# Weight-remainder subtraction for one of the four stream slots moved from Vector to GpSimd, with a ready semaphore per slot

A Trainium2 kernel in raw Bass, reviewed for correctness before it was run.

## The reference

~~~python
import jax, jax.numpy as jnp
from jax import lax
import numpy as np
D_MODEL = 2048
BATCH = 1
SEQ = 256
DEPTH = 1
MIX_WIDTH = D_MODEL
MLA_WIDTH = D_MODEL // 2
HGRN_WIDTH = MIX_WIDTH - MLA_WIDTH
MLA_HEADS = 8
MLA_V_DIM = MLA_WIDTH // MLA_HEADS
MLA_NOPE_DIM = 128
MLA_ROPE_DIM = 64
MLA_Q_RANK = D_MODEL // 4
MLA_KV_RANK = D_MODEL // 8
ROPE_BASE = 10000.0
Q_BLOCK = 128
HGRN_HEADS = 8
HGRN_KEY_DIM = 128
HGRN_VAL_DIM = HGRN_WIDTH // HGRN_HEADS
HGRN_QK_WIDTH = HGRN_HEADS * HGRN_KEY_DIM
HGRN_CHUNK = 64
D_FF = 4 * D_MODEL
NORM_EPS = 1e-6
N_MOD = 6
IN_WIDTH = MLA_Q_RANK + MLA_KV_RANK + MLA_ROPE_DIM + 3 * HGRN_QK_WIDTH + 2 * HGRN_WIDTH
def _in_proj_offsets():
    widths = (MLA_Q_RANK, MLA_KV_RANK, MLA_ROPE_DIM, HGRN_QK_WIDTH, HGRN_QK_WIDTH,
              HGRN_QK_WIDTH, HGRN_WIDTH, HGRN_WIDTH)
    return [int(o) for o in np.cumsum(widths)[:-1]]
def _rmsnorm(x, g):
    xf = x.astype(jnp.float32)
    y = xf * lax.rsqrt(jnp.mean(xf * xf, axis=-1, keepdims=True) + NORM_EPS)
    return (y * g.astype(jnp.float32)).astype(x.dtype)
def _rope_angles(positions):
    half = MLA_ROPE_DIM // 2
    inv_freq = ROPE_BASE ** (-jnp.arange(half, dtype=jnp.float32) / half)
    ang = positions.astype(jnp.float32)[..., None] * inv_freq
    return jnp.cos(ang), jnp.sin(ang)
def _apply_rope(x, cos, sin):
    x1, x2 = jnp.split(x.astype(jnp.float32), 2, axis=-1)
    return jnp.concatenate([x1 * cos - x2 * sin, x1 * sin + x2 * cos], axis=-1).astype(x.dtype)
def _mla(q_lat, kv_lat, k_rope, cos, sin, q_norm_g, kv_norm_g, w_uq, w_ukv):
    B, S, _ = q_lat.shape
    H = MLA_HEADS
    q = (_rmsnorm(q_lat, q_norm_g) @ w_uq).reshape(B, S, H, MLA_NOPE_DIM + MLA_ROPE_DIM)
    q_nope = q[..., :MLA_NOPE_DIM]
    q_rope = _apply_rope(q[..., MLA_NOPE_DIM:], cos[:, :, None, :], sin[:, :, None, :])
    kv = (_rmsnorm(kv_lat, kv_norm_g) @ w_ukv).reshape(B, S, H, MLA_NOPE_DIM + MLA_V_DIM)
    k_nope, v = kv[..., :MLA_NOPE_DIM], kv[..., MLA_NOPE_DIM:]
    k_rope = _apply_rope(k_rope, cos, sin)
    scale = (MLA_NOPE_DIM + MLA_ROPE_DIM) ** -0.5
    nb = S // Q_BLOCK
    def to_blocks(t):
        return t.reshape(B, nb, Q_BLOCK, *t.shape[2:]).swapaxes(0, 1)
    def attend(blk):
        qn, qr = blk
        s = (jnp.einsum('bqhd,bkhd->bhqk', qn, k_nope)
             + jnp.einsum('bqhr,bkr->bhqk', qr, k_rope))
        p = jax.nn.softmax(s.astype(jnp.float32) * scale, axis=-1).astype(v.dtype)
        return jnp.einsum('bhqk,bkhd->bqhd', p, v)
    o = lax.map(attend, (to_blocks(q_nope), to_blocks(q_rope)))
    return o.swapaxes(0, 1).reshape(B, S, H * MLA_V_DIM)
def _gla_chunkwise(q, k, v, log_f):
    B, S, H, Dk = q.shape
    Dv = v.shape[-1]
    n = S // HGRN_CHUNK
    def to_chunks(t):
        return t.reshape(B, n, HGRN_CHUNK, H, t.shape[-1]).transpose(1, 0, 3, 2, 4)
    qc, kc, vc = to_chunks(q), to_chunks(k), to_chunks(v)
    bc = jnp.cumsum(to_chunks(log_f), axis=3)
    mask = jnp.tril(jnp.ones((HGRN_CHUNK, HGRN_CHUNK), dtype=bool))[None, None, :, :, None]
    def step(state, inp):
        q_, k_, v_, b_ = inp
        rel = jnp.where(mask, b_[:, :, :, None, :] - b_[:, :, None, :, :], -jnp.inf)
        a = jnp.einsum('bhtd,bhsd,bhtsd->bhts', q_, k_, jnp.exp(rel))
        o = (jnp.einsum('bhts,bhse->bhte', a, v_)
             + jnp.einsum('bhtd,bhde->bhte', q_ * jnp.exp(b_), state))
        b_last = b_[:, :, -1:, :]
        state = (state * jnp.exp(b_last)[:, :, 0, :, None]
                 + jnp.einsum('bhsd,bhse->bhde', k_ * jnp.exp(b_last - b_), v_))
        return state, o
    state0 = jnp.zeros((B, H, Dk, Dv), jnp.float32)
    _, o = lax.scan(step, state0, (qc, kc, vc, bc))
    return o.transpose(1, 0, 3, 2, 4).reshape(B, S, H, Dv)
def _hgrn2_direction(q, f_logit, v, lb):
    f = lb + (1.0 - lb) * jax.nn.sigmoid(f_logit.astype(jnp.float32))
    return _gla_chunkwise(q.astype(jnp.float32), 1.0 - f, v.astype(jnp.float32), jnp.log(f))
def _lower_bound(lb_logits, layer):
    p = jax.nn.softmax(lb_logits.astype(jnp.float32), axis=0)
    return jnp.cumsum(p, axis=0)[layer].reshape(HGRN_HEADS, HGRN_KEY_DIM)
def _hgrn2_bidir(hq, f_fwd, f_bwd, hi, hg, lb_fwd, lb_bwd, norm_g):
    B, S, _ = hq.shape
    q = hq.reshape(B, S, HGRN_HEADS, HGRN_KEY_DIM)
    ff = f_fwd.reshape(B, S, HGRN_HEADS, HGRN_KEY_DIM)
    fb = f_bwd.reshape(B, S, HGRN_HEADS, HGRN_KEY_DIM)
    v = hi.reshape(B, S, HGRN_HEADS, HGRN_VAL_DIM)
    o_fwd = _hgrn2_direction(q, ff, v, lb_fwd)
    o_bwd = jnp.flip(_hgrn2_direction(jnp.flip(q, 1), jnp.flip(fb, 1), jnp.flip(v, 1), lb_bwd), 1)
    o = _rmsnorm(o_fwd + o_bwd, norm_g).reshape(B, S, HGRN_WIDTH)
    return (o * jax.nn.silu(hg.astype(jnp.float32))).astype(hq.dtype)
def first_inputs(seed: int = 0) -> dict:
    key = jax.random.key(seed)
    ks = jax.random.split(key, 24)
    f32 = jnp.float32
    def nrm(k, shape, fan_in, s=1.0):
        return jax.random.normal(k, shape, f32) * (s * fan_in ** -0.5)
    def gain(k, shape):
        return 1.0 + 0.05 * jax.random.normal(k, shape, f32)
    offs = jax.random.randint(ks[2], (BATCH, 1), 0, 1024, dtype=jnp.int32)
    positions = (jnp.arange(SEQ, dtype=jnp.int32)[None, :] + offs).astype(jnp.int32)
    return {
        "x": jax.random.normal(ks[0], (BATCH, SEQ, D_MODEL), f32),
        "c": jax.random.normal(ks[1], (BATCH, D_MODEL), f32),
        "positions": positions,
        "w_mod": nrm(ks[3], (DEPTH, D_MODEL, N_MOD * D_MODEL), D_MODEL, 0.5),
        "b_mod": 0.01 * jax.random.normal(ks[4], (DEPTH, N_MOD * D_MODEL), f32),
        "pre_mix_g": gain(ks[5], (DEPTH, D_MODEL)),
        "post_mix_g": gain(ks[6], (DEPTH, D_MODEL)),
        "pre_mlp_g": gain(ks[7], (DEPTH, D_MODEL)),
        "post_mlp_g": gain(ks[8], (DEPTH, D_MODEL)),
        "w_in": nrm(ks[9], (DEPTH, D_MODEL, IN_WIDTH), D_MODEL),
        "q_norm_g": gain(ks[10], (DEPTH, MLA_Q_RANK)),
        "kv_norm_g": gain(ks[11], (DEPTH, MLA_KV_RANK)),
        "w_uq": nrm(ks[12], (DEPTH, MLA_Q_RANK, MLA_HEADS * (MLA_NOPE_DIM + MLA_ROPE_DIM)), MLA_Q_RANK),
        "w_ukv": nrm(ks[13], (DEPTH, MLA_KV_RANK, MLA_HEADS * (MLA_NOPE_DIM + MLA_V_DIM)), MLA_KV_RANK),
        "hgrn_norm_g": gain(ks[14], (DEPTH, HGRN_VAL_DIM)),
        "hgrn_lb_logits_fwd": 0.1 * jax.random.normal(ks[15], (DEPTH + 1, HGRN_QK_WIDTH), f32),
        "hgrn_lb_logits_bwd": 0.1 * jax.random.normal(ks[16], (DEPTH + 1, HGRN_QK_WIDTH), f32),
        "w_out": nrm(ks[17], (DEPTH, MIX_WIDTH, D_MODEL), MIX_WIDTH),
        "w_up": nrm(ks[18], (DEPTH, D_MODEL, D_FF), D_MODEL),
        "w_down": nrm(ks[19], (DEPTH, D_FF, D_MODEL), D_FF),
    }
def first_block(x, c, positions, w_mod, b_mod, pre_mix_g, post_mix_g, pre_mlp_g, post_mlp_g,
              w_in, q_norm_g, kv_norm_g, w_uq, w_ukv, hgrn_norm_g, hgrn_lb_logits_fwd,
              hgrn_lb_logits_bwd, w_out, w_up, w_down):
    cos, sin = _rope_angles(positions)
    cond = jax.nn.silu(c)
    offsets = _in_proj_offsets()
    for layer in range(DEPTH):
        mod = (cond @ w_mod[layer] + b_mod[layer]).astype(x.dtype)
        shift_a, scale_a, gate_a, shift_m, scale_m, gate_m = [
            m[:, None, :] for m in jnp.split(mod, N_MOD, axis=-1)]
        h = _rmsnorm(x, pre_mix_g[layer]) * (1.0 + scale_a) + shift_a
        proj = h @ w_in[layer]
        q_lat, kv_lat, k_rope, hq, f_fwd, f_bwd, hi, hg = jnp.split(proj, offsets, axis=-1)
        attn_out = _mla(q_lat, kv_lat, k_rope, cos, sin, q_norm_g[layer], kv_norm_g[layer],
                        w_uq[layer], w_ukv[layer])
        rec_out = _hgrn2_bidir(hq, f_fwd, f_bwd, hi, hg,
                               _lower_bound(hgrn_lb_logits_fwd, layer),
                               _lower_bound(hgrn_lb_logits_bwd, layer), hgrn_norm_g[layer])
        mix = jnp.concatenate([attn_out, rec_out], axis=-1) @ w_out[layer]
        x = x + gate_a * _rmsnorm(mix, post_mix_g[layer])
        h = _rmsnorm(x, pre_mlp_g[layer]) * (1.0 + scale_m) + shift_m
        y = jnp.square(jax.nn.relu(h @ w_up[layer])) @ w_down[layer]
        x = x + gate_m * _rmsnorm(y, post_mlp_g[layer])
    return x
GRID_W = 64
WIN_R = 8
WIN_C = 16
ATTN_HEADS = 8
HEAD_DIM = 128
D_ATTN = ATTN_HEADS * HEAD_DIM
D_CONV = D_MODEL // 2
CONV_WIDTH = 31
CONV_PAD = CONV_WIDTH // 2
D_FF_2 = -(-8 * D_MODEL // (3 * 256)) * 256
EPS = 1e-6
IN_SPLITS = [D_ATTN, D_ATTN, D_ATTN, D_CONV, D_CONV, D_MODEL, D_MODEL]
N_IN = sum(IN_SPLITS)
def rms_norm(x, g):
    xf = x.astype(jnp.float32)
    y = xf * lax.rsqrt(jnp.mean(xf * xf, axis=-1, keepdims=True) + EPS) * g.astype(jnp.float32)
    return y.astype(x.dtype)
def layer_norm(x, g, b):
    xf = x.astype(jnp.float32)
    mu = jnp.mean(xf, axis=-1, keepdims=True)
    xc = xf - mu
    var = jnp.mean(xc * xc, axis=-1, keepdims=True)
    y = xc * lax.rsqrt(var + EPS) * g.astype(jnp.float32) + b.astype(jnp.float32)
    return y.astype(x.dtype)
def neighbourhood_attention(q, k, v, rpb):
    B, S, H, Dh = q.shape
    rows = S // GRID_W
    kr = min(WIN_R, rows)
    kc = min(WIN_C, GRID_W)
    qg = q.reshape(B, rows, GRID_W, H, Dh)
    kg = k.reshape(B, rows, GRID_W, H, Dh)
    vg = v.reshape(B, rows, GRID_W, H, Dh)
    col = jnp.arange(GRID_W)
    col_start = jnp.clip(col - kc // 2, 0, GRID_W - kc)
    col_idx = col_start[:, None] + jnp.arange(kc)[None, :]
    dc = col_idx - col[:, None]
    rpb_cols = rpb[:, :, dc + WIN_C - 1]
    scale = HEAD_DIM ** -0.5
    def one_row(r):
        r_start = jnp.clip(r - kr // 2, 0, rows - kr)
        kb = lax.dynamic_slice_in_dim(kg, r_start, kr, axis=1)
        vb = lax.dynamic_slice_in_dim(vg, r_start, kr, axis=1)
        kw = kb[:, :, col_idx]
        vw = vb[:, :, col_idx]
        qr = lax.dynamic_index_in_dim(qg, r, axis=1, keepdims=False)
        s = jnp.einsum('bwhd,biwjhd->bhwij', qr, kw).astype(jnp.float32) * scale
        dr = r_start + jnp.arange(kr) - r
        bias = jnp.transpose(rpb_cols[:, dr + WIN_R - 1], (0, 2, 1, 3))
        s = s + bias[None].astype(jnp.float32)
        p = jax.nn.softmax(s.reshape(B, H, GRID_W, kr * kc), axis=-1)
        p = p.reshape(B, H, GRID_W, kr, kc).astype(vw.dtype)
        return jnp.einsum('bhwij,biwjhd->bwhd', p, vw)
    out = lax.map(one_row, jnp.arange(rows))
    return jnp.transpose(out, (1, 0, 2, 3, 4)).reshape(B, S, H * Dh)
def conformer_conv(a, b, w_dw, b_dw, ln_g, ln_b, w_pw):
    z = a * jax.nn.sigmoid(b)
    z = lax.conv_general_dilated(
        z, w_dw[:, None, :].astype(z.dtype), window_strides=(1,),
        padding=[(CONV_PAD, CONV_PAD)],
        dimension_numbers=('NWC', 'WIO', 'NWC'),
        feature_group_count=z.shape[-1]) + b_dw
    z = layer_norm(z, ln_g, ln_b)
    z = jax.nn.silu(z)
    return z @ w_pw
def second_inputs(seed: int = 0) -> dict:
    key = jax.random.key(seed)
    ks = jax.random.split(key, 20)
    f32 = jnp.float32
    nrm = lambda k, shape, s: jax.random.normal(k, shape, f32) * s
    gain = lambda k, n: 1.0 + 0.05 * jax.random.normal(k, (DEPTH, n), f32)
    return {
        'x': jax.random.normal(ks[0], (BATCH, SEQ, D_MODEL), f32),
        'mix_pre_g': gain(ks[1], D_MODEL),
        'mix_post_g': gain(ks[2], D_MODEL),
        'w_in': nrm(ks[3], (DEPTH, D_MODEL, N_IN), D_MODEL ** -0.5),
        'rpb': nrm(ks[4], (DEPTH, ATTN_HEADS, 2 * WIN_R - 1, 2 * WIN_C - 1), 0.1),
        'w_attn_o': nrm(ks[5], (DEPTH, D_ATTN, D_MODEL), D_ATTN ** -0.5),
        'w_dw': nrm(ks[6], (DEPTH, CONV_WIDTH, D_CONV), CONV_WIDTH ** -0.5),
        'b_dw': nrm(ks[7], (DEPTH, D_CONV), 0.02),
        'conv_ln_g': gain(ks[8], D_CONV),
        'conv_ln_b': nrm(ks[9], (DEPTH, D_CONV), 0.02),
        'w_conv_o': nrm(ks[10], (DEPTH, D_CONV, D_MODEL), D_CONV ** -0.5),
        'w_out': nrm(ks[11], (DEPTH, D_MODEL, D_MODEL), D_MODEL ** -0.5),
        'ffn_pre_g': gain(ks[12], D_MODEL),
        'ffn_post_g': gain(ks[13], D_MODEL),
        'w_gate_up': nrm(ks[14], (DEPTH, D_MODEL, 2 * D_FF_2), D_MODEL ** -0.5),
        'w_down': nrm(ks[15], (DEPTH, D_FF_2, D_MODEL), D_FF_2 ** -0.5),
    }
def second_block(x, mix_pre_g, mix_post_g, w_in, rpb, w_attn_o, w_dw, b_dw,
              conv_ln_g, conv_ln_b, w_conv_o, w_out, ffn_pre_g, ffn_post_g,
              w_gate_up, w_down):
    B, S, D = x.shape
    split_pts = list(np.cumsum(IN_SPLITS)[:-1])
    h = x
    for l in range(DEPTH):
        u = rms_norm(h, mix_pre_g[l])
        proj = u @ w_in[l]
        q, k, v, ca, cb, ga, gb = jnp.split(proj, split_pts, axis=-1)
        q = q.reshape(B, S, ATTN_HEADS, HEAD_DIM)
        k = k.reshape(B, S, ATTN_HEADS, HEAD_DIM)
        v = v.reshape(B, S, ATTN_HEADS, HEAD_DIM)
        y_attn = neighbourhood_attention(q, k, v, rpb[l]) @ w_attn_o[l]
        y_conv = conformer_conv(ca, cb, w_dw[l], b_dw[l], conv_ln_g[l],
                                conv_ln_b[l], w_conv_o[l])
        merged = jax.nn.sigmoid(ga) * y_attn + jax.nn.sigmoid(gb) * y_conv
        h = h + rms_norm(merged @ w_out[l], mix_post_g[l])
        u = rms_norm(h, ffn_pre_g[l])
        gate, up = jnp.split(u @ w_gate_up[l], 2, axis=-1)
        f = (jax.nn.silu(gate) * up) @ w_down[l]
        h = h + rms_norm(f, ffn_post_g[l])
    return h
def setup_inputs(seed=0):
    out = dict(first_inputs(seed))
    for name, value in second_inputs(seed + 1).items():
        if name != "x":
            out[name + "_2"] = value
    return out
def reference(
    x, c, positions, w_mod, b_mod, pre_mix_g, post_mix_g, pre_mlp_g, post_mlp_g, w_in, q_norm_g,
    kv_norm_g, w_uq, w_ukv, hgrn_norm_g, hgrn_lb_logits_fwd, hgrn_lb_logits_bwd, w_out, w_up,
    w_down, mix_pre_g_2, mix_post_g_2, w_in_2, rpb_2, w_attn_o_2, w_dw_2, b_dw_2, conv_ln_g_2,
    conv_ln_b_2, w_conv_o_2, w_out_2, ffn_pre_g_2, ffn_post_g_2, w_gate_up_2, w_down_2,
):
    x = first_block(
        x, c, positions, w_mod, b_mod, pre_mix_g, post_mix_g, pre_mlp_g, post_mlp_g, w_in,
        q_norm_g, kv_norm_g, w_uq, w_ukv, hgrn_norm_g, hgrn_lb_logits_fwd, hgrn_lb_logits_bwd,
        w_out, w_up, w_down,
    )
    return second_block(
        x, mix_pre_g_2, mix_post_g_2, w_in_2, rpb_2, w_attn_o_2, w_dw_2, b_dw_2, conv_ln_g_2,
        conv_ln_b_2, w_conv_o_2, w_out_2, ffn_pre_g_2, ffn_post_g_2, w_gate_up_2, w_down_2,
    )
_drawn_inputs = setup_inputs
def setup_inputs(seed=0):
    import zlib
    import numpy as np
    out = dict(_drawn_inputs(seed))
    spreads = {}
    factors = {'post_mix_g': 2.77,
     'pre_mlp_g': 2.831,
     'post_mlp_g': 2.819,
     'q_norm_g': 8.0,
     'kv_norm_g': 5.683,
     'hgrn_norm_g': 12.739,
     'hgrn_lb_logits_fwd': 3.093,
     'hgrn_lb_logits_bwd': 3.414,
     'rpb_2': 2.677,
     'conv_ln_b_2': 3.74,
     'b_dw_2': 2.782}
    for name, (base, spread) in spreads.items():
        noise = np.random.default_rng([zlib.crc32(name.encode()), seed]).standard_normal(out[name].shape)
        drawn = base * np.exp(spread * noise) if base else spread * noise
        out[name] = __import__('jax').numpy.asarray(drawn.astype(out[name].dtype))
    for name, factor in factors.items():
        out[name] = (out[name] * factor).astype(out[name].dtype)
    return out
~~~

## The kernel before

This version passed the check below.

Parts that the change does not touch are left out, as marked.

~~~python
from contextlib import ExitStack
import numpy as np
import concourse.bass as bass
from concourse import mybir
F32 = mybir.dt.float32
F32R = mybir.dt.float32r
I32 = mybir.dt.int32
U8 = mybir.dt.uint8
ALU = mybir.AluOpType
ACT = mybir.ActivationFunctionType
AX = mybir.AxisListType
P = 128
T = 256
D = 2048
DT = D // P
HEADS = 8
KT = 4
CW = 256
NK = 2
NW = 512
SLOTS = 4
MW = 1024
SECTION_PIECES = 2 * DT
MOD_SLOTS = 4
EPS = 1e-6
Q_RANK, KV_RANK, ROPE = 512, 256, 64
D_FF, D_FF2 = 8192, 5632
N_MOD = 6
MLA_SCALE = 192 ** -0.5
NA_SCALE = 128 ** -0.5
GRID_W, WIN_C, WIN_R, GRID_ROWS = 64, 16, 8, 4
RPB_H, RPB_W = 2 * WIN_R - 1, 2 * WIN_C - 1
TAPS = 31
PAD = TAPS // 2
LEVELS = [1, 2, 4, 8, 16, 32, 64]
N_STEPS = 2 * len(LEVELS)
ROUND_TAPS = 10, 4, 17
TWO_PI = 2 * np.pi
VECTORS = [("c", 16), ("b_mod", 96), ("pre_mix_g", 16), ("post_mix_g", 16), ("pre_mlp_g", 16),
# ... lines 40 to 47 left out
N_COLUMNS = _at
V_TILES = -(-N_COLUMNS // P)
C_IDENT, C_FLIP, C_RT, C_WIN, C_FREQ, C_HEAD = 0, 128, 256, 320, 384, 385
C_COLS = 385 + 2 * HEADS
def constants():
# ... lines 53 to 62 left out
    c[:, C_WIN:C_WIN + GRID_W] = np.where(np.tile(outside, (2, 1)), -1e30, 0.0)
    freq = np.float32(10000.0) ** (-np.arange(half, dtype=np.float32) / np.float32(half))
    c[ROPE:, C_FREQ] = np.tile(freq, 2)
# ... lines 66 to 74 left out
EXTRA = {"plain": 0, "relu2": 3, "add": 1, "gated": 1, "gated_add": 2, "gate": 1, "up": 3, "tokens": 0}
class Linear:
    def __init__(self, w, act, row_tile=0, row_tiles=DT, col0=0, width=CW, tiles=(0, P), out=None,
                 kind="plain", step=CW, tmp=None):
        self.w, self.act, self.row_tile, self.row_tiles = w, act, row_tile, row_tiles
# ... lines 80 to 87 left out
class Phase:
    def __init__(self, name, iters, body, side=None):
        self.name, self.iters, self.body, self.side = name, iters, body, side
        self.chunks = [(b, k0, kn) for b, (lin, _, _) in enumerate(body) for k0, kn in lin.chunks]
        self.n_chunks = len(self.chunks)
        self.n_panels = len(body)
        self.slot_uses = [sum(j % SLOTS == s for j in range(self.n_chunks)) for s in range(SLOTS)]
def plan_sides(phases):
    pieces = products = 0
    for ph in phases:
        if ph.side:
# ... lines 99 to 101 left out
            products += ph.side.pieces * ph.side.rows * ph.iters
def plan(phases, uses):
    chunks, uses, panels, extras = 0, list(uses), 0, 0
    last = [None] * SLOTS
# ... lines 106 to 118 left out
def build(nc, d, out):
    ctx = ExitStack()
    with ctx:
        at = [-(-nc.sbuf_base // 32) * 32]
        SBUF_END = nc.sbuf_usable_end
# ... lines 124 to 131 left out
        def sem(name):
            return ctx.enter_context(nc.semaphore(name))
# ... lines 134 to 159 left out
        ps = ctx.enter_context(nc.psum_tensor("ps", [P, 8, 512], F32))
# ... lines 161 to 229 left out
        down = [lin(d["w_down"][0], ff1, row_tile=h * ff_half, row_tiles=ff_half, out=ym1,
                    kind="add" if h else "plain", tmp=tmp1) for h in range(2)]
        in_2 = lin(d["w_in_2"][0], acts, out=pr2)
        att_o = lin(d["w_attn_o_2"][0], heads_2, row_tiles=8, out=gate2[:, 0:16, :], kind="gated", tmp=tmp2)
        conv_o = lin(d["w_conv_o_2"][0], acts[:, 8:16], row_tiles=8, out=gate2[:, 0:16, :],
                     kind="gated_add", tmp=tmp2)
        out_2 = lin(d["w_out_2"][0], acts, out=y2)
        gate_l = lin(d["w_gate_up_2"][0], acts, out=None, kind="gate", tmp=tmp3)
        up_l = lin(d["w_gate_up_2"][0], acts, col0=ug, out=ff2, kind="up", tmp=tmp3)
        down2 = lin(d["w_down_2"][0], ff2, row_tiles=D_FF2 // P, width=NW, step=NW, out=y_tok, kind="tokens")
        phases = plan([
            Phase("in_h", 8, [(in_h, 0, 2), (in_h, 1, 2)], Side(2, 2, 8)),
            Phase("in_m", 1, [(in_h, 16, 0), (in_h, 17, 0), (in_h, 18, 0), (in_h, 19, 0),
                              (in_m, 0, 0), (in_m, 1, 0), (in_m, 2, 0), (in_r, 0, 0)]),
            Phase("uq", 2, [(uq, i, 4) for i in range(4)]),
            Phase("ukv", 2, [(ukv, i, 4) for i in range(4)]),
            Phase("w_o", panels // 2, [(w_o, 0, 2), (w_o, 1, 2)], Side(4, 4, 8)),
            Phase("up_0", 8, [(up[0], 0, 2), (up[0], 1, 2)], Side(2, 5, 4)),
            Phase("down_0", panels // 2, [(down[0], 0, 2), (down[0], 1, 2)]),
            Phase("up_1", 8, [(up[1], 0, 2), (up[1], 1, 2)]),
            Phase("down_1", panels // 2, [(down[1], 0, 2), (down[1], 1, 2)]),
            Phase("in_c", 4, [(in_2, 12, 2), (in_2, 13, 2)]),
            Phase("in_qk", 4, [(in_2, 0, 2), (in_2, 1, 2)]),
            Phase("in_v", 1, [(in_2, 8 + i, 0) for i in range(4)]),
            Phase("in_g", 1, [(in_2, 20 + i, 0) for i in range(16)]),
            Phase("att_o", 1, [(att_o, i, 0) for i in range(panels)]),
            Phase("conv_o", panels // 2, [(conv_o, 0, 2), (conv_o, 1, 2)]),
            Phase("out_2", panels // 2, [(out_2, 0, 2), (out_2, 1, 2)]),
            Phase("gate_up", D_FF2 // CW, [(gate_l, 0, 1), (up_l, 0, 1)]),
            Phase("down_2", 1, [(down2, i, 0) for i in range(D // NW)]),
        ], uses=[DT] * SLOTS)
        plan_sides(phases)
        by_name = {ph.name: ph for ph in phases}
        landed = [sem(f"landed{s}") for s in range(SLOTS)]
        hi_ready = sem("hi_ready")
        lo_ready = sem("lo_ready")
        chunk_used = sem("chunk_used")
        half_ready = sem("half_ready")
        summed = sem("summed")
        mod_products = sem("mod_products")
        mod_landed = [sem(f"mod_landed{s}") for s in range(MOD_SLOTS)]
        side_products = sem("side_products")
        mod_mm = sem("mod_mm")
        mods_done = sem("mods_done")
        extra = sem("extra")
        sigmoid_ready = sem("sigmoid_ready")
        def chunk_seq(ph, it, j):
            return ph.chunk0 + it * ph.n_chunks + j
        def freed(ph, it, j, first):
            if j >= SLOTS:
                return chunk_seq(ph, it, j - SLOTS) + 1
            if first:
                before = ph.last_before[j % SLOTS]
                return None if before is None else before + 1
            return chunk_seq(ph, it - 1, max(i for i in range(ph.n_chunks) if i % SLOTS == j % SLOTS)) + 1
        def panel_seq(ph, it, b):
            return ph.panel0 + it * ph.n_panels + b
        def piece_seq(ph, it, i):
            return ph.side.piece0 + it * ph.side.pieces + i
        def side_all(name):
            s = by_name[name].side
            return s.product0 + s.rows * s.pieces * by_name[name].iters
        def pieces_at(ph, j):
            every = ph.n_chunks // ph.side.pieces if ph.side else 1
            return [j // every] if ph.side and j % every == every - 1 else []
        def extra_seq(ph, it, b):
            return ph.extra0 + it * ph.n_extra + sum(EXTRA[x.kind] for x, _, _ in ph.body[:b])
        def bank_pair(ph, b):
            return (ph.panel0 + b) % 2
        def summed_all(name):
            ph = by_name[name]
            return ph.panel0 + ph.n_panels * ph.iters
        def extra_all(name):
            ph = by_name[name]
            return ph.extra0 + ph.n_extra * ph.iters
        def column(name, i=0, n=1):
            return cols[:, COLUMN[name] + i:COLUMN[name] + i + n]
# ... lines 307 to 311 left out
        UNITS = 2 * HEADS
        ATT_STEPS = UNITS + 3
# ... lines 314 to 418 left out
        def _(sp):
            sp.dma_start(consts[:, :], d["consts"]).then_inc(loads, 16)
            for dst, src in vector_loads(d, v_rows, early=True):
                sp.dma_start(dst, src).then_inc(loads, 16)
            def mod_piece(section, pair, s):
                rows = bass.ds(pair * (2 * P) + (s // 2) * P, P)
                col = section * D + (s % 2) * MW
                sp.dma_start(w_mod_slots[:, s, :], w_mod[rows, col:col + MW]).then_inc(landed[s], 16)
            for section in range(2):
                for s in range(SLOTS):
                    if section:
                        sp.wait_ge(mod_products, SECTION_PIECES - SLOTS + s + 1)
                    mod_piece(section, 0, s)
                if section == 0:
                    for half in range(2):
                        sp.dma_start(x_nat[:, half, :], d["x"][0, half * P:(half + 1) * P, :]).then_inc(x_loads, 16)
                with sp.Fori(1, DT // 2) as pair:
                    for s in range(SLOTS):
                        sp.wait_ge(mod_products, pair * SLOTS + (section * SECTION_PIECES - SLOTS + s + 1))
                        mod_piece(section, pair, s)
            def chunk(ph, it, j, first):
                b, k0, kn = ph.chunks[j]
                lin_, p0, stride = ph.body[b]
                free = freed(ph, it, j, first)
                if free is not None:
                    sp.wait_ge(lo_ready, free)
                else:
                    sp.wait_ge(mod_products, 2 * SECTION_PIECES - SLOTS + j + 1)
                row = (lin_.row_tile + k0) * P
                panel = p0 + it * stride
                src = lin_.w[row:row + kn * P, bass.ds(panel * lin_.step + lin_.col0, lin_.width)]
                slot = j % SLOTS
                to = wide[0][:, slot, 0:kn, :] if lin_.by_token else w_raw[:, slot, 0:kn, 0:lin_.width]
                sp.dma_start(to, src.rearrange("(k p) n -> p k n", p=P)).then_inc(landed[slot], 16)
            def side(ph, it, i, first):
                s = ph.side
                n = piece_seq(ph, it, i)
                if not (first and n < MOD_SLOTS):
                    before = s.product0 + (it * s.pieces + (i + 1 - MOD_SLOTS)) * s.rows
                    if first and i < MOD_SLOTS:
                        before = s.product0
                    sp.wait_ge(side_products, before)
                col = s.section * D + i * s.width
                src = w_mod[bass.ds(it * (s.rows * P), s.rows * P), col:col + s.width]
                sp.dma_start(mod_w[:, i % MOD_SLOTS, :].rearrange("p (k n) -> p k n", k=s.rows),
                             src.rearrange("(k p) n -> p k n", p=P)).then_inc(mod_landed[i % MOD_SLOTS], 16)
            for ph in phases:
                if ph.name == "w_o":
                    sp.wait_ge(h_lo, 1)
                for j in range(ph.n_chunks):
                    chunk(ph, 0, j, True)
                    for i in pieces_at(ph, j):
                        side(ph, 0, i, True)
                if ph.iters > 1:
                    with sp.Fori(1, ph.iters) as it:
                        for j in range(ph.n_chunks):
                            chunk(ph, it, j, False)
                            for i in pieces_at(ph, j):
                                side(ph, it, i, False)
            for g in range(8):
                half, quarter = divmod(g, 4)
                cut = slice(quarter * NW, (quarter + 1) * NW)
                sp.wait_ge(out_ready, g + 1)
                sp.dma_start(out[0, half * P:(half + 1) * P, cut], y_tok[:, half, cut]).then_inc(out_stored, 16)
            sp.wait_ge(out_stored, 8 * 16)
        @block.gpsimd
        def _(pool):
            pool.dma_start(masks_i[:, :], d["masks"]).then_inc(late_loads, 16)
            for dst, src in vector_loads(d, v_rows, early=False):
                pool.dma_start(dst, src).then_inc(late_loads, 16)
            pool.wait_ge(h_lo, 1)
            pool.dma_start(pos_i[ROPE:P, :],
                           d["positions"][0:1, :].to_broadcast([ROPE, T])).then_inc(pos_landed, 16)
            pool.wait_ge(*r_m1.added(4))
            for r in range(GRID_ROWS):
                for i in range(GRID_ROWS):
                    src = bass.AP(d["rpb_2"].tensor,
                                  (i - r + WIN_R - 1) * RPB_W + WIN_C - 1 - (GRID_W - 1),
                                  [[1, GRID_W], [RPB_H * RPB_W, HEADS], [1, GRID_W]])
                    rows = slice((r % 2) * GRID_W, (r % 2 + 1) * GRID_W)
                    pool.dma_start(bias[rows, r // 2, :, i, :], src).then_inc(bias_landed, 16)
            pool.wait_ge(extra, extra_all("gate_up"))
            pool.dma_start(g_row[:, :], d["ffn_post_g_2"][0:1, :].to_broadcast([P, D])).then_inc(g_row_landed, 16)
        @block.tensor
        def _(pe):
            def panel(ph, it, b, first, opens=False):
                lin_ = ph.body[b][0]
                seq, pair = panel_seq(ph, it, b), bank_pair(ph, b)
                if not (first and ph.panel0 + b < 2):
                    pe.wait_ge(summed, seq - 1)
                ids = chunk_ids(ph, b)
                for j in ids:
                    _, k0, kn = ph.chunks[j]
                    slot = j % SLOTS
                    pe.wait_ge(lo_ready, chunk_seq(ph, it, j) + 1)
                    if first and b == 0 and ph.name in ready:
                        pe.wait_ge(*ready[ph.name](k0 + kn))
                    for k in range(kn):
                        kk = k0 + k
                        at_first, at_last = j == ids[0] and k == 0, j == ids[-1] and k == kn - 1
                        for n, c in enumerate(lin_.tiles):
                            hi = w_hi[:, slot, k, c:c + P]
                            lo = w_lo[:, slot, k, c:c + P]
                            bank = 2 * pair + n
                            pe.matmul(ps[:, bank, :], hi, lin_.act[:, kk, :, :], start=at_first,
                                      stop=False, skip_group_check=True)
                            mm = pe.matmul(ps[:, bank, 0:T], lo, lin_.act[:, kk, 0, :], start=False,
                                           stop=at_last, skip_group_check=True)
                    mm.then_inc(chunk_used, 1)
                    beside(ph, j)
                if ph.name in out_norm and not first:
                    n = out_norm[ph.name]
                    for i in range(2):
                        done = (it * 2 + (b - 2)) * 2 + i
                        pe.wait_ge(*n.squared(done + 1))
                        pe.matmul(ps[:, 5, 0:T], ones[:, :], ring[:, 2 * b + i, :], stop=False,
                                  start=opens and b == i == 0,
                                  skip_group_check=True).then_inc(n.added.sem, 1)
            def token_panel(ph, b):
                lin_ = ph.body[b][0]
                seq, pair = panel_seq(ph, 0, b), bank_pair(ph, b)
                pe.wait_ge(summed, seq - 1)
                if b >= 2:
                    pe.wait_ge(panel_squared, 2 * (b - 1))
                ids = chunk_ids(ph, b)
                for j in ids:
                    _, k0, kn = ph.chunks[j]
                    slot = j % SLOTS
                    pe.wait_ge(lo_ready, chunk_seq(ph, 0, j) + 1)
                    if b == 0 and ph.name in ready:
                        pe.wait_ge(*ready[ph.name](k0 + kn))
                    for k in range(kn):
                        at_first, at_last = j == ids[0] and k == 0, j == ids[-1] and k == kn - 1
                        hi, lo = wide[1][:, slot, k, :], wide[2][:, slot, k, :]
                        for half in range(2):
                            o = ps[:, 2 * pair + half, :]
                            a_hi, a_lo = (lin_.act[:, k0 + k, i, half * P:(half + 1) * P] for i in range(2))
                            pe.matmul(o, a_hi, hi, start=at_first, stop=False)
                            pe.matmul(o, a_hi, lo, start=False, stop=False)
                            mm = pe.matmul(o, a_lo, hi, start=False, stop=at_last)
                    mm.then_inc(chunk_used, 1)
                    beside(ph, j)
            def turn_residual(g):
                half, quarter = divmod(g, 4)
                if g >= 4:
                    pe.wait_ge(x_tok_moved, g - 3)
                for i in range(4):
                    mm = pe.transpose(ps[:, 4 + g % 4, i * P:(i + 1) * P],
                                      x_res[:, 4 * quarter + i, half * P:(half + 1) * P], ident)
                mm.then_inc(x_tok_turned, 1)
            def relu_tiles(name):
                return lambda k: (extra, by_name[name].extra0 + 3 * (k // 2))
            ready = {
                "in_h": a_x1.lo, "up_0": a_x2.lo, "in_c": a_x3.lo, "gate_up": a_x4.lo,
                "w_o": lambda k: att1.lo(min(k, HEADS)), "att_o": att2.lo,
                "conv_o": lambda k: s_conv.lo(k // 2), "out_2": lambda k: s_merged.lo(k // 2),
                "down_0": relu_tiles("up_0"), "down_1": relu_tiles("up_1"),
                "down_2": lambda k: (extra, by_name["gate_up"].extra0 + 4 * (k // 2)),
            }
            def norm(n, first=0):
# ... lines 579 to 665 left out
            def hgrn_start():
# ... lines 667 to 669 left out
                for h in range(HEADS):
                    for half in range(2):
                        i = 2 * h + half
                        cut = slice(half * P, (half + 1) * P)
                        pe.matmul(ps[:, 4 + i // 4, (i % 4) * P:(i % 4 + 1) * P], qb[:, h, cut],
                                  hq[:, h, cut], start=True, stop=True).then_inc(diag_mm, 1)
                pe.wait_ge(diag_moved, 4)
                pe.wait_ge(q_done, 2)
# ... lines 678 to 721 left out
            def before_in_m():
                pe.wait_ge(summed, summed_all("in_h"))
                pe.wait_ge(side_products, side_all("in_h"))
                sum_mods(mod_acc, 4)
                pe.wait_ge(mods_done, 8)
                hgrn_start()
                level_step(0)
            def before_uq():
                pe.wait_ge(summed, summed_all("in_m"))
                hgrn_end()
                pe.wait_ge(*a_q.lo(4))
                pe.wait_ge(*a_kv.lo(2))
            def before_w_o():
                pe.wait_ge(summed, summed_all("ukv"))
                pe.wait_ge(h_lo, 1)
                for first_, tiles, n in ((0, proj[ROPE:P, 6:7, :], 1), (1, q1, 4)):
# ... lines 738 to 753 left out
            def before_up_0():
                pe.wait_ge(summed, summed_all("w_o"))
                norm(n_y1, DT - 4)
                pe.wait_ge(side_products, side_all("w_o"))
                sum_mods(mod_acc, 2)
                norm(n_x2)
            def before_down_0():
                pe.wait_ge(side_products, side_all("up_0"))
                sum_mods(mod_acc, 2)
            def before_in_c():
                pe.wait_ge(extra, extra_all("down_1"))
                norm(n_m1, DT - 4)
                norm(n_x3)
# ... lines 767 to 770 left out
            def before_in_g():
                pe.wait_ge(summed, summed_all("in_v"))
                pe.wait_ge(bias_done, 8)
                turn_values(att2.v, att2.v_turned)
# ... lines 775 to 782 left out
            def before_gate_up():
                pe.wait_ge(summed, summed_all("out_2"))
                norm(n_y2, DT - 4)
                norm(n_x4)
# ... lines 787 to 810 left out
        def _(act):
            def split(ph, it, b, first, ids):
                lin_ = ph.body[b][0]
                for j in ids:
                    kn, slot = ph.chunks[j][2], j % SLOTS
                    uses = ph.use0[slot] + it * ph.slot_uses[slot] + j // SLOTS + 1
                    act.wait_ge(landed[slot], uses * 16)
                    free = freed(ph, it, j, first)
                    if free is not None:
                        act.wait_ge(chunk_used, free)
                    if lin_.by_token:
                        act.copy(wide[1][:, slot, 0:kn, :], wide[0][:, slot, 0:kn, :]).then_inc(hi_ready, 1)
                    else:
                        act.copy(w_hi[:, slot, 0:kn, 0:lin_.width],
                                 w_raw[:, slot, 0:kn, 0:lin_.width]).then_inc(hi_ready, 1)
                    if not (first and b == 0):
                        beside(ph, it, j, first)
            def evict(ph, it, b, first):
                lin_ = ph.body[b][0]
                seq = panel_seq(ph, it, b)
                act.wait_ge(chunk_used, chunk_seq(ph, it, chunk_ids(ph, b)[-1]) + 1)
                if lin_.by_token:
                    squares_by_token(ph, b)
# ... lines 834 to 967 left out
            def hgrn_end():
# ... lines 969 to 981 left out
                for i in range(4):
                    cut = slice(i * 512, (i + 1) * 512)
                    act.wait_ge(ho_mm, 2 * i + 2)
                    act.copy(flat[:, cut], ps[:, 4 + i, :]).then_inc(ho_moved, 1)
                    act.wait_ge(ho_moved, i + 1)
                    act.activation(squared[:, cut], flat[:, cut], ACT.Square).then_inc(ho_sq, 1)
                act.activation(hb[:, :, :], hg[:, :, :], ACT.Sigmoid).then_inc(hg_sig, 1)
                root(rstd_h, ho_stat)
                act.wait_ge(h_out, 2)
                act.copy(acts[:, HEADS:2 * HEADS, 0, :], qb[:, :, :]).then_inc(h_hi, 1)
            def before_in_m():
                act.wait_ge(summed, summed_all("in_h"))
                hgrn_start()
            def before_uq():
                act.wait_ge(summed, summed_all("in_m"))
                hgrn_end()
            def before_ukv():
# ... lines 999 to 1004 left out
            def before_up_0():
                act.wait_ge(summed, summed_all("w_o"))
                norm(n_y1, first=DT - 2)
                norm(n_x2, r_y1)
                apply(a_x2)
            def gate_z():
                act.wait_ge(summed, summed_all("in_c"))
                act.activation(cb, cb, ACT.Sigmoid).then_inc(cb_sig, 1)
            def before_in_c():
                act.wait_ge(extra, extra_all("down_1"))
                norm(n_m1, first=DT - 2)
                norm(n_x3, r_m1)
                apply(a_x3)
            def before_att_o():
                act.wait_ge(summed, summed_all("in_g"))
                act.activation(gate2[:, 0:DT, :], gate2[:, 0:DT, :], ACT.Sigmoid).then_inc(gates_sig, 1)
            def before_in_g():
# ... lines 1022 to 1025 left out
            def before_out_2():
                act.wait_ge(extra, extra_all("conv_o"))
                split_tiles(s_merged)
            def before_gate_up():
                act.wait_ge(summed, summed_all("out_2"))
                norm(n_y2, first=DT - 2)
                norm(n_x4, r_y2)
                apply(a_x4)
            hooks = {"in_h": before_in_h, "in_m": before_in_m, "uq": before_uq, "ukv": before_ukv, "w_o": before_w_o,
                     "up_0": before_up_0, "in_c": before_in_c,
                     "in_qk": gate_z, "in_g": before_in_g, "att_o": before_att_o,
                     "conv_o": before_conv_o, "out_2": before_out_2, "gate_up": before_gate_up}
            start()
            follow_stream(act, phases, split, evict, hooks, beside)
            act.wait_ge(sq_sum, 2)
            act.activation(stat[:, :], stat[:, :], ACT.Sqrt).then_inc(sq_root, 1)
        @block.vector
        def _(dve):
            count = [0]
            def link(ins):
                ins.then_inc(dve_chain, 1)
                count[0] += 1
                dve.wait_ge(dve_chain, count[0])
            def split(ph, it, b, first, ids):
                lin_ = ph.body[b][0]
                for j in ids:
                    kn, slot = ph.chunks[j][2], j % SLOTS
                    dve.wait_ge(hi_ready, chunk_seq(ph, it, j) + 1)
                    cut = (slice(None), slot, slice(0, kn), slice(0, lin_.width))
                    raw, high, low = wide if lin_.by_token else (w_raw, w_hi, w_lo)
                    dve.tensor_tensor(low[cut], raw[cut], high[cut].bitcast(F32),
                                      ALU.subtract).then_inc(lo_ready, 1)
                    if not (first and b == 0):
                        beside(ph, it, j, first)
            def beside(ph, it, j, first):
                for i in pieces_at(ph, j):
                    modulation(ph, it, i, first)
                if ph.name == "in_m" and j % 2 == 1 and 3 <= j < 2 * N_STEPS + 3:
                    level_step((j - 3) // 2)
                if ph.name == "in_v" and j % 2 == 1:
                    bias_step((j - 1) // 2)
                if ph.name == "in_g" and j % 3 == 2 and (j - 2) // 3 < ATT_STEPS:
                    attention_step(att2, (j - 2) // 3)
                if ph.name == "att_o":
                    layer_norm_step(j)
                if ph.name in ("in_qk", "in_v", "in_g"):
                    round_ = ("in_qk", "in_v", "in_g").index(ph.name)
                    taps, before = ROUND_TAPS[round_], sum(ROUND_TAPS[:round_])
                    tiles = HEADS // ph.iters
                    steps = tiles * taps
                    for n in range(j * steps // ph.n_chunks, (j + 1) * steps // ph.n_chunks):
                        i, tap = divmod(n, taps)
                        convolution(it * tiles + i, before + tap, it * steps + (HEADS * before + n))
            def modulation(ph, it, i, first):
                s = ph.side
                slot = i % MOD_SLOTS
                uses = (s.piece0 + i) // MOD_SLOTS + it * (s.pieces // MOD_SLOTS) + 1
                dve.wait_ge(mod_landed[slot], uses * 16)
                acc = mod_acc[:].rearrange("p a b -> p (a b)")[:, i * s.width:(i + 1) * s.width]
                done = s.product0 + (it * s.pieces + i) * s.rows
                for k in range(s.rows):
                    w = mod_w[:, slot, k * s.width:(k + 1) * s.width]
                    c = silu_c[:, bass.ds(it * s.rows + (DT + k), 1)]
                    if first and k == 0:
# ... lines 1090 to 1108 left out
            def evict(ph, it, b, first):
# ... lines 1110 to 1120 left out
                if lin_.kind == "plain":
                    dve.tensor_tensor(lin_.out[:, tiles, :], high, low, ALU.add).then_inc(summed, 1)
                    return
                tmp = lin_.tmp[:, pair, :, :]
                dve.tensor_tensor(tmp, high, low, ALU.add).then_inc(summed, 1)
                dve.wait_ge(summed, seq + 1)
                if lin_.kind == "add":
# ... lines 1128 to 1140 left out
                else:
# ... lines 1142 to 1149 left out
                    dve.wait_ge(extra, ex + 2)
                    dve.tensor_tensor(lin_.out[:, tiles, 1, :], tmp, hi.bitcast(F32), ALU.subtract).then_inc(extra, 1)
            def weigh_by_gain(ph, b):
                dve.wait_ge(chunk_used, chunk_seq(ph, 0, chunk_ids(ph, b)[-1]) + 1)
                dve.wait_ge(g_row_landed, 16)
                cut, bank = slice(b * NW, (b + 1) * NW), 2 * bank_pair(ph, b)
# ... lines 1156 to 1169 left out
            def apply(a):
                def low(k):
                    dve.wait_ge(*a.hi(k + 1))
                    hi = a.dst[:, k, 0, :].bitcast(F32)
# ... lines 1174 to 1205 left out
            def split_tiles(s):
                for n, k in enumerate(range(0, s.tiles, 2)):
                    dve.wait_ge(*s.hi(n + 1))
                    dve.tensor_tensor(s.dst[:, k:k + 2, 1, :], s.src[:, k:k + 2, :],
                                      s.dst[:, k:k + 2, 0, :].bitcast(F32), ALU.subtract).then_inc(s.lo.sem, 1)
            def attention_step(a, u):
                if u < UNITS:
# ... lines 1213 to 1236 left out
                if u >= 4 and u % 2 == 0 and (u - 4) // 2 < HEADS:
                    h = (u - 4) // 2
                    dve.wait_ge(*a.hi(h + 1))
                    dve.tensor_tensor(a.dst[:, h, 1, :], ps[:, 7, 0:T], a.dst[:, h, 0, :].bitcast(F32),
                                      ALU.subtract).then_inc(a.lo.sem, 1)
            def bias_step(i):
                outside = consts[:, C_WIN:C_WIN + GRID_W].rearrange("p (o c) -> p o c", o=1)
# ... lines 1244 to 1248 left out
            def layer_norm_step(j):
# ... lines 1250 to 1254 left out
                if 1 <= j <= 4:
                    for k in (2 * j - 2, 2 * j - 1):
                        dve.tensor_tensor(zc[:, k, :], zc[:, k, :], mean[:, :], ALU.subtract).then_inc(ln_center, 1)
                if j == 8:
                    dve.wait_ge(ln_mm, 1 + HEADS)
# ... lines 1260 to 1282 left out
            def start():
# ... lines 1284 to 1288 left out
                for section in range(2):
                    done = section * SECTION_PIECES
                    landings = section * DT // 2
                    def piece(pair, s, first):
# ... lines 1293 to 1297 left out
                        else:
                            dve.wait_ge(mod_products, pair * SLOTS + (done + s - 1))
                            ins = dve.scalar_tensor_tensor(acc, w_mod_slots[:, s, :], c_k, acc,
                                                           ALU.mult, ALU.add)
# ... lines 1302 to 1314 left out
            def hgrn_start():
                for i, name in enumerate(("hgrn_lb_logits_fwd", "hgrn_lb_logits_bwd")):
                    dve.tensor_tensor(lb[:, 2 * i, :], column(name, 0, HEADS), column(name, HEADS, HEADS),
                                      ALU.subtract).then_inc(lb_diff, 1)
                dve.wait_ge(lb_sig, 2)
                for i in range(2):
# ... lines 1321 to 1364 left out
            def hgrn_end():
# ... lines 1366 to 1389 left out
                dve.tensor_tensor(acts[:, HEADS:2 * HEADS, 1, :], qb[:, :, :],
                                  acts[:, HEADS:2 * HEADS, 0, :].bitcast(F32), ALU.subtract).then_inc(h_lo, 1)
                dve.wait_ge(h_lo, 1)
            def before_in_m():
                dve.wait_ge(summed, summed_all("in_h"))
                hgrn_start()
            def before_uq():
                dve.wait_ge(summed, summed_all("in_m"))
                hgrn_end()
            def rope_angles():
# ... lines 1400 to 1418 left out
            def before_w_o():
                r = slice(ROPE, P)
                dve.wait_ge(sines, 1)
                dve.wait_ge(summed, summed_all("ukv"))
                dve.wait_ge(rot_mm, 1)
                kr = proj[r, 6, :]
# ... lines 1425 to 1441 left out
            def before_up_0():
                dve.wait_ge(summed, summed_all("w_o"))
                gate_gain("post_mix_g", 2)
                norm(n_y1)
# ... lines 1446 to 1450 left out
            def before_in_c():
                dve.wait_ge(extra, extra_all("down_1"))
                gate_gain("post_mlp_g", 5)
                norm(n_m1)
# ... lines 1455 to 1461 left out
            def before_att_o():
                dve.wait_ge(summed, summed_all("in_g"))
                dve.wait_ge(conv_step, TAPS * HEADS)
                dve.wait_ge(gates_sig, 1)
# ... lines 1466 to 1468 left out
            def before_out_2():
                dve.wait_ge(extra, extra_all("conv_o"))
                split_tiles(s_merged)
            def before_gate_up():
                dve.wait_ge(summed, summed_all("out_2"))
                norm(n_y2)
                residual(r_y2, column("mix_post_g_2", 0, DT))
# ... lines 1476 to 1483 left out
            follow_stream(dve, phases, split, evict, hooks, beside)
            dve.wait_ge(panel_squared, 2 * len(by_name["down_2"].body))
            dve.tensor_reduce(stat[:, :], ss[:, :, :], AX.X, ALU.add).then_inc(sq_sum, 1)
            dve.wait_ge(sq_sum, 1)
# ... lines 1488 to 1490 left out
            dve.wait_ge(sq_inv, 1)
            dve.wait_ge(summed, summed_all("down_2"))
            dve.wait_ge(x_tok_moved, 8)
            for g in range(8):
# ... lines 1495 to 1497 left out
                dve.scalar_tensor_tensor(y, y, stat[:, half:half + 1], x_tok[:, half, cut],
                                         ALU.mult, ALU.add).then_inc(out_ready, 1)
def follow_stream(eng, phases, split, evict, hooks, beside):
    def run(ph, it, first, before):
        for b in range(len(ph.body)):
# ... lines 1503 to 1536 left out
N_VECTOR_LOADS = sum((COLUMN[n] + r - 1) // P - COLUMN[n] // P + 1 for n, r in VECTORS)
N_EARLY_VECTORS = sum(COLUMN[n] < P for n, _ in VECTORS)
N_EARLY = 1 + N_EARLY_VECTORS
N_LATE = 1 + N_VECTOR_LOADS - N_EARLY_VECTORS
INPUTS = ["x", "positions", "w_mod", "w_in", "w_uq", "w_ukv", "w_out", "w_up", "w_down", "w_in_2",
          "rpb_2", "w_attn_o_2", "w_conv_o_2", "w_out_2", "w_gate_up_2", "w_down_2"]
def kernel(**inputs):
# ... lines 1544 to 1550 left out
    for key, a in arrays.items():
        d[key[3:]] = nc.dram_tensor(key, a.shape, mybir.dt.from_np(a.dtype), kind="ExternalInput").ap()
    out = nc.dram_tensor("out", (1, T, D), F32, kind="ExternalOutput").ap()
# ... lines 1554 to 1557 left out
~~~

## The change

Each streamed weight chunk is split into a float32r high part and a remainder `raw - high`. All remainders used to run on the Vector engine. The change gives those of the last slot to the GpSimd engine, which until now only issued DMAs, to take a quarter of this work off Vector. Two engines now produce remainders, so the single `lo_ready` counter becomes one counter per slot, and the DMA queue and TensorE wait on their own slot's count through `lo_uses`.

~~~diff
--- before.py
+++ after.py
@@ -261,9 +261,9 @@
         plan_sides(phases)
         by_name = {ph.name: ph for ph in phases}
         landed = [sem(f"landed{s}") for s in range(SLOTS)]
         hi_ready = sem("hi_ready")
-        lo_ready = sem("lo_ready")
+        lo_ready = [sem(f"lo_ready{s}") for s in range(SLOTS)]
         chunk_used = sem("chunk_used")
         half_ready = sem("half_ready")
         summed = sem("summed")
         mod_products = sem("mod_products")
@@ -281,8 +281,10 @@
             if first:
                 before = ph.last_before[j % SLOTS]
                 return None if before is None else before + 1
             return chunk_seq(ph, it - 1, max(i for i in range(ph.n_chunks) if i % SLOTS == j % SLOTS)) + 1
+        def lo_uses(ph, it, j):
+            return ph.use0[j % SLOTS] + it * ph.slot_uses[j % SLOTS] + (j // SLOTS + 1 - DT)
         def panel_seq(ph, it, b):
             return ph.panel0 + it * ph.n_panels + b
         def piece_seq(ph, it, i):
             return ph.side.piece0 + it * ph.side.pieces + i
@@ -440,9 +442,9 @@
                 b, k0, kn = ph.chunks[j]
                 lin_, p0, stride = ph.body[b]
                 free = freed(ph, it, j, first)
                 if free is not None:
-                    sp.wait_ge(lo_ready, free)
+                    sp.wait_ge(lo_ready[j % SLOTS], lo_uses(ph, it, j) - 1)
                 else:
                     sp.wait_ge(mod_products, 2 * SECTION_PIECES - SLOTS + j + 1)
                 row = (lin_.row_tile + k0) * P
                 panel = p0 + it * stride
@@ -485,21 +487,42 @@
         def _(pool):
             pool.dma_start(masks_i[:, :], d["masks"]).then_inc(late_loads, 16)
             for dst, src in vector_loads(d, v_rows, early=False):
                 pool.dma_start(dst, src).then_inc(late_loads, 16)
+            def remainders(ph, it):
+                slot = SLOTS - 1
+                for j in range(slot, ph.n_chunks, SLOTS):
+                    b, _, kn = ph.chunks[j]
+                    lin_ = ph.body[b][0]
+                    cut = (slice(None), slot, slice(0, kn), slice(0, lin_.width))
+                    raw, high, low = wide if lin_.by_token else (w_raw, w_hi, w_lo)
+                    pool.wait_ge(hi_ready, chunk_seq(ph, it, j) + 1)
+                    pool.tensor_tensor(low[cut], raw[cut], high[cut].bitcast(F32),
+                                       ALU.subtract).then_inc(lo_ready[slot], 1)
+            def remainders_of(names):
+                for ph in phases:
+                    if ph.name in names:
+                        remainders(ph, 0)
+                        if ph.iters > 1:
+                            with pool.Fori(1, ph.iters) as it:
+                                remainders(ph, it)
+            remainders_of(("in_h", "in_m"))
             pool.wait_ge(h_lo, 1)
             pool.dma_start(pos_i[ROPE:P, :],
                            d["positions"][0:1, :].to_broadcast([ROPE, T])).then_inc(pos_landed, 16)
+            remainders_of(("uq", "ukv", "w_o", "up_0", "down_0", "up_1", "down_1"))
             pool.wait_ge(*r_m1.added(4))
             for r in range(GRID_ROWS):
                 for i in range(GRID_ROWS):
                     src = bass.AP(d["rpb_2"].tensor,
                                   (i - r + WIN_R - 1) * RPB_W + WIN_C - 1 - (GRID_W - 1),
                                   [[1, GRID_W], [RPB_H * RPB_W, HEADS], [1, GRID_W]])
                     rows = slice((r % 2) * GRID_W, (r % 2 + 1) * GRID_W)
                     pool.dma_start(bias[rows, r // 2, :, i, :], src).then_inc(bias_landed, 16)
+            remainders_of(("in_c", "in_qk", "in_v", "in_g", "att_o", "conv_o", "out_2", "gate_up"))
             pool.wait_ge(extra, extra_all("gate_up"))
             pool.dma_start(g_row[:, :], d["ffn_post_g_2"][0:1, :].to_broadcast([P, D])).then_inc(g_row_landed, 16)
+            remainders_of(("down_2",))
         @block.tensor
         def _(pe):
             def panel(ph, it, b, first, opens=False):
                 lin_ = ph.body[b][0]
@@ -509,9 +532,9 @@
                 ids = chunk_ids(ph, b)
                 for j in ids:
                     _, k0, kn = ph.chunks[j]
                     slot = j % SLOTS
-                    pe.wait_ge(lo_ready, chunk_seq(ph, it, j) + 1)
+                    pe.wait_ge(lo_ready[slot], lo_uses(ph, it, j))
                     if first and b == 0 and ph.name in ready:
                         pe.wait_ge(*ready[ph.name](k0 + kn))
                     for k in range(kn):
                         kk = k0 + k
@@ -543,9 +566,9 @@
                 ids = chunk_ids(ph, b)
                 for j in ids:
                     _, k0, kn = ph.chunks[j]
                     slot = j % SLOTS
-                    pe.wait_ge(lo_ready, chunk_seq(ph, 0, j) + 1)
+                    pe.wait_ge(lo_ready[slot], lo_uses(ph, 0, j))
                     if b == 0 and ph.name in ready:
                         pe.wait_ge(*ready[ph.name](k0 + kn))
                     for k in range(kn):
                         at_first, at_last = j == ids[0] and k == 0, j == ids[-1] and k == kn - 1
@@ -1049,13 +1072,14 @@
             def split(ph, it, b, first, ids):
                 lin_ = ph.body[b][0]
                 for j in ids:
                     kn, slot = ph.chunks[j][2], j % SLOTS
-                    dve.wait_ge(hi_ready, chunk_seq(ph, it, j) + 1)
-                    cut = (slice(None), slot, slice(0, kn), slice(0, lin_.width))
-                    raw, high, low = wide if lin_.by_token else (w_raw, w_hi, w_lo)
-                    dve.tensor_tensor(low[cut], raw[cut], high[cut].bitcast(F32),
-                                      ALU.subtract).then_inc(lo_ready, 1)
+                    if slot < SLOTS - 1:
+                        dve.wait_ge(hi_ready, chunk_seq(ph, it, j) + 1)
+                        cut = (slice(None), slot, slice(0, kn), slice(0, lin_.width))
+                        raw, high, low = wide if lin_.by_token else (w_raw, w_hi, w_lo)
+                        dve.tensor_tensor(low[cut], raw[cut], high[cut].bitcast(F32),
+                                          ALU.subtract).then_inc(lo_ready[slot], 1)
                     if not (first and b == 0):
                         beside(ph, it, j, first)
             def beside(ph, it, j, first):
                 for i in pieces_at(ph, j):
~~~

## The check

The check is the build for the chip, then a run in the instruction-level simulator with its race detector on. The run must end, and the outputs must be finite and agree with the reference within bounds. The ways it can end:

A. it passes
B. a data race: two accesses to the same memory (SBUF, PSUM or DRAM) that nothing orders, a PSUM bank conflict among them
C. a semaphore race: a wait that different increments can meet, or an increment or clear that is not ordered with a wait and can change what the wait sees
D. deadlock or hang: instructions wait on each other for ever, whether the build finds the cycle, the simulator stops, or the run times out
E. NaN or inf turns up in an output or on the way
F. wrong values: finite, but they differ from the reference by more than the check allows
G. a read of memory that was never written or still holds another tile's data, or an access out of bounds
H. the build refuses the kernel: no space, an operand or instruction that the hardware rules do not allow, or a check of the builder such as low-precision accumulation
I. the chip stops the program with an error

## The review, before the run

**Counts.** `lo_uses` is `use0 + it * slot_uses + (j // SLOTS + 1 - DT)`. `plan` starts `use0` at `DT` = 16 because the modulation stream lands 2·32 pieces over 4 slots, 16 each. In `in_h` at `it` = 0, j = 3 gives 1 and j = 7 gives 2. With two uses per trip, `it` = 1, j = 3 gives 3. Pool increments `lo_ready[3]` once for each j in 3, 7, …, for `it` = 0 and then in `Fori(1, iters)`, which matches. From the shapes shown, each phase has a multiple of four chunks (8, 32, 4, 16, 64, 88), so slots stay aligned across phases. The name lists given to `remainders_of` cover all 18 phases once and in order.

**Semaphore ownership.** Slots 0 to 2 are incremented only by Vector and slot 3 only by Pool. `hi_ready` keeps one producer and gains a second `wait_ge` reader, which is harmless.

**Raw slot.** SP waits `lo_uses - 1`, the previous use of that slot. That remainder ran after ACT's copy through `hi_ready`, so both readers have finished. The first four chunks still wait on `mod_products`.

**High and low slots.** ACT overwrites `w_hi` after `chunk_used` reaches `free`. PE raised that count after waiting on `lo_ready[slot]`, so the remainder's read of `high` is finished. Pool writes `low` after `hi_ready`, which follows the same `chunk_used`, so PE's old reads and Pool's own previous write are ordered. Successive Pool instructions do not rely on program order, which the Trainium skill's "GPSIMD Engine Reference" says would not suffice across cores.

**Lost implicit ordering.** PE at slot 3 now sees Pool's progress rather than Vector's. Accumulator reuse has its own `pe.wait_ge(summed, seq - 1)`, and activations have `ready` or waits in the hooks. What remains is a possible alias of `w_lo` slot 3 with a start-up buffer that only Vector's program order protected. `x_nat` is also 16 KiB per partition. The allocations are not shown, but ACT's `start()` and `mod_products` precede Pool's first write.

**Pool's in-order waits** are the main hang risk.
- `h_lo` comes after the `in_h` and `in_m` remainders. It needs `summed_all("in_m")` and `hgrn_end`. Neither needs a `uq` slot-3 chunk, since `uq` panel 0 is chunk 0 only.
- `r_m1.added(4)` comes after `down_1`. The `in_c` hook runs after the split of `in_c` panel 0, and Vector no longer waits for that panel's chunk 3. ACT needs only `landed` and `chunk_used` from `down_1`.
- `extra_all("gate_up")` precedes the `down_2` remainders and deserves the least trust. Panel 0 of `down_2` has 22 chunks. If ACT and Vector split all of them before evicting the last `gate_up` panel, ACT stops at chunk 7, whose load on SP waits for Pool's remainder of chunk 3. PE then waits for Pool, and Pool waits for that eviction. If at most seven chunks are split first, the eviction runs and Pool is released. `split` takes an explicit `ids`, whereas `panel` and `evict` call `chunk_ids` themselves. This points to a partial first group, most naturally `SLOTS` chunks, but the body of `follow_stream` is hidden. Issuing the `g_row` load first is required, because `weigh_by_gain` waits for it.

**Operands.** All three operands are in SBUF with full partitions and the same shapes and float32r output as before. The skill's GPSIMD page lists `tensor_tensor` as an ordinary elementwise instruction and only rules out PSUM. float32r output on Pool is not documented either way. Three more semaphores are needed, and the total in use is not shown.

**Numerics.** It is the same fp32 subtraction with the same output dtype. No uninitialised read appears, since PE reads `low` only after its slot count and over the same `cut`.

**Vector running ahead.** Skipping the slot-3 wait lets Vector reach `beside` earlier. `modulation` waits on `mod_landed`, and the visible later steps use their own semaphores.

Chances: A 0.73, B 0.06, C 0.02, D 0.10, E 0.01, F 0.02, G 0.01, H 0.04, I 0.01.

Forecast: A

## The result

The version passed the check. It also gave the right result on a Trainium2 chip.

## An earlier try

An earlier version of this change deadlocked:

~~~text
DeadlockException: Deadlock detected!
simulate(): machine quiescent with 66 timeline(s) still parked — deadlock:
  core 0 I-10530: parked on DeviceAcquire { device: Engine { engine: PE, component: WAIT_STAGE }, role: OTHER, parts: DeviceParts { mask: 65535, mode: 0 } }
  core 0 I-10530: parked on SemWait { wait: SyncWait { sync_type: semaphore, id: 107, ant_name: Some("lo_ready2"), wait_mode: sem_ge_imm, wait_value: Some(203), wait_reg: None }, receive_overhead_ns: 29 }
  core 0 I-10531: parked on DeviceAcquire { device: Engine { engine: PE, component: WAIT_STAGE }, role: OTHER, parts: DeviceParts { mask: 65535, mode: 0 } }
  core 0 I-10532: parked on DeviceAcquire { device: Engine { engine: PE, component: WAIT_STAGE }, role: OTHER, parts: DeviceParts { mask: 65535, mode: 0 } }
  core 0 I-10533: parked on DeviceAcquire { device: Engine { engine: PE, component: WAIT_STAGE }, role: OTHER, parts: DeviceParts { mask: 65535, mode: 0 } }
  core 0 I-10534: parked on DeviceAcquire { device: Engine { engine: PE, component: WAIT_STAGE }, role: OTHER, parts: DeviceParts { mask: 65535, mode: 0 } }
[cut]
~~~

From that version to this one:

~~~diff
--- before.py
+++ after.py
@@ -512,21 +512,22 @@
             remainders_of(("uq", "ukv", "w_o", "up_0", "down_0", "up_1", "down_1"))
             pool.wait_ge(*r_m1.added(4))
             for r in range(GRID_ROWS):
                 for i in range(GRID_ROWS):
                     src = bass.AP(d["rpb_2"].tensor,
                                   (i - r + WIN_R - 1) * RPB_W + WIN_C - 1 - (GRID_W - 1),
                                   [[1, GRID_W], [RPB_H * RPB_W, HEADS], [1, GRID_W]])
                     rows = slice((r % 2) * GRID_W, (r % 2 + 1) * GRID_W)
                     pool.dma_start(bias[rows, r // 2, :, i, :], src).then_inc(bias_landed, 16)
-            remainders_of(("in_c", "in_qk", "in_v", "in_g", "att_o", "conv_o", "out_2", "gate_up", "down_2"))
+            remainders_of(("in_c", "in_qk", "in_v", "in_g", "att_o", "conv_o", "out_2", "gate_up"))
             pool.wait_ge(extra, extra_all("gate_up"))
             pool.dma_start(g_row[:, :], d["ffn_post_g_2"][0:1, :].to_broadcast([P, D])).then_inc(g_row_landed, 16)
+            remainders_of(("down_2",))
         @block.tensor
         def _(pe):
             def panel(ph, it, b, first, opens=False):
                 lin_ = ph.body[b][0]
                 seq, pair = panel_seq(ph, it, b), bank_pair(ph, b)
                 if not (first and ph.panel0 + b < 2):
                     pe.wait_ge(summed, seq - 1)
                 ids = chunk_ids(ph, b)
                 for j in ids:
~~~

## Why

**Counts per slot.** `lo_uses` must equal the number of remainders made in that slot, including the current one.
- `use0` opens at 16 for the modulation pieces, and `- DT` removes them. For `in_h`, trip 0, j = 3 this gives 16 + 0 + (0 + 1 - 16) = 1.
- With at most four row tiles to a chunk, the phases before `down_2` make 16+8+2+2+8+16+16+16+16+8+8+4+16+4+4+8+44 = 196 remainders per slot. The last `gate_up` trip (21, j = 7) gives 168 + 42 + (2 - 16) = 196, which agrees.
- Without `- DT`, the first PE wait would ask for 17 from a counter that can only reach 1 (not run).

**One producer per counter.** Vector skips slot 3 by `if slot < SLOTS - 1`, and Pool starts its loop at `slot = SLOTS - 1`. With a single shared `lo_ready`, PE's wait of 4 for chunk 3 could have been met by Vector's chunks 0, 1, 2 and 4 while Pool had not yet written (not run).

**Reuse of the slot.** SP reloads raw data after `lo_uses(ph, it, j) - 1`, that is, after the previous remainder in that slot. That remainder follows ACT's copy through `hi_ready`. ACT overwrites the high part after `chunk_used`, and Pool writes the low part after the `hi_ready` that follows. PE's old reads are therefore over in both cases.

**Pool's waits in program order.** This is where the earlier try failed.
- Pool, in code order: every `down_2` remainder, then `pool.wait_ge(extra, extra_all("gate_up"))`, then the `g_row` load.
- Vector, in the order deduced here: the eviction of `down_2` panel 0, which through `weigh_by_gain` (its call is left out) runs `dve.wait_ge(g_row_landed, 16)`, then the remainders still left in panel 1.
- PE was parked on `lo_ready2` ≥ 203. Slot 2 opens `down_2` at 196, so this is its seventh use there, j = 6·4 + 2 = 26.
- At two row tiles to a chunk (44 tiles, 22 chunks a panel), chunk 26 is the fifth chunk of panel 1. This fits Vector having gone past four chunks of panel 1, 22 to 25 (23 is Pool's), and then turned to evict panel 0.
- Vector therefore waits for `g_row`, and PE waits for Vector's chunk 26. Pool can get no further than chunk 31: ACT copies that chunk only after PE has used chunk 27, and 27 comes after 26 on PE. The `g_row` load stands behind chunk 31 on Pool, so the circle is closed.

The only difference in the version that passed is `remainders_of(("down_2",))` moved below the load. Vector's wait now depends on a load that no `down_2` remainder precedes.

**The new order must not make a circle of its own.** Pool now waits for all of `gate_up` before making `down_2` chunk 3. PE reaches that chunk after the last `gate_up` panel, whose eviction needs PE's finished chunks and in the printed lines shows no wait for a `down_2` remainder. ACT would first need chunk 3 used at its copy of chunk 7. The group of four inferred from the earlier try is below that limit, if it is the same at the change of phase, and the pass agrees.

**The other two gates.** `pool.wait_ge(h_lo, 1)` and `pool.wait_ge(*r_m1.added(4))` stand at the same places in both versions. The earlier try came past both to reach `down_2`.

**Not settled.** The deadlock message is cut, so the positions of Vector, Pool and ACT are deduced. The body of `follow_stream`, the chunk sizes and the buffer allocations are left out. No timing is shown, so whether moving the work saved any is unknown.

## On a chip

The run on a Trainium2 chip gave the right result, so the values are confirmed there for the runs made. The skill's "GPSIMD Engine Reference" says consecutive Pool instructions are not a barrier between cores, and in the code each remainder has its own `hi_ready` wait and `lo_ready[slot]` increment; speed is not shown.

## The review in hindsight

The forecast was right. The deciding step was to list Pool's blocking waits in program order and to ask at each whether the awaited event could need a slot-3 remainder placed later on Pool.

At the third gate it named the true danger: "Issuing the `g_row` load first is required, because `weigh_by_gain` waits for it." The earlier try, with the load after the `down_2` remainders, deadlocked, and the only edit between the two versions moves them below it.

It also gave the exact limit of the new order: "If at most seven chunks are split first, the eviction runs and Pool is released." It left the size of the first group open and guessed `SLOTS` chunks from the `ids` argument of `split`. The earlier try supports the guess: PE stopped at `down_2` chunk 26, which is 22 + 4.

The possible alias of `w_lo` slot 3 with a start-up buffer was kept as a small chance and not used to decide. That was fair, because the allocations are left out, and the race detector reported nothing.

## What to carry to other kernels

When work moves onto an engine that so far only issued loads, its existing waits and loads become links in the stream's dependencies. For each of them, check that the awaited event needs nothing later on that engine, and that no engine needs the load in order to supply what the engine does before it. A semaphore value in a deadlock message, counted back to a phase and chunk, shows where the waiting engine stands and which producer's step it lacks. When one producer becomes two, give each counter a single producer and check the formula at the first trip and the last.
